# A change to a kernel

A Trainium2 kernel in raw Bass. Each change is traced through the code before it is run; then its result is given, and at the end why.

## The inputs

From the reference program:

~~~python
D_MODEL = 1024
BATCH = 1
SEQ = 1024
DEPTH = 2
GRID_W = 64
CTX_LEN = 256
W_CONV = D_MODEL
W_LRU = D_MODEL
W_EVEN = W_CONV + W_LRU
N_LRU_HEADS = 8
LRU_HEAD_DIM = W_LRU // N_LRU_HEADS
CONV_WIDTH = 31
CONV_PAD = (15, 15)
SHORT_CONV_WIDTH = 4
SHORT_CONV_PAD = (2, 1)
LRU_C = 8.0
W_POOL = 2 * D_MODEL
POOL_WINDOWS = (2, 4, 8, 16)
N_POOL_GROUPS = len(POOL_WINDOWS)
POOL_GROUP_DIM = W_POOL // N_POOL_GROUPS
N_EVEN = (DEPTH + 1) // 2
N_ODD = DEPTH // 2
RMS_EPS = 1e-6
LN_EPS = 1e-5
PLE_DIM = 256
N_MIXERS = 2
EPS = 1e-6
GLA_HEADS = 4
GLA_KEY_DIM = D_MODEL // 2
GLA_VAL_DIM = D_MODEL
GLA_DK = GLA_KEY_DIM // GLA_HEADS
GLA_DV = GLA_VAL_DIM // GLA_HEADS
GLA_GATE_RANK = 16
GLA_GATE_NORMALIZER = 16.0
GLA_CHUNK = 64
GLA_IN = 2 * GLA_KEY_DIM + 2 * GLA_VAL_DIM + GLA_GATE_RANK
FOX_HEADS = 16
FOX_WIDTH = D_MODEL
FOX_HD = FOX_WIDTH // FOX_HEADS
FOX_BLOCK = 128
FOX_IN = 4 * FOX_WIDTH + FOX_HEADS
N_GLA = (DEPTH + 1) // 2
N_FOX = DEPTH // 2
def setup_inputs(seed=0):
    out = dict(first_inputs(seed))
    for name, value in second_inputs(seed + 1).items():
        if name != "x":
            out[name + "_2"] = value
    return out
def setup_inputs(seed=0):
    import zlib
    import numpy as np
    out = dict(_drawn_inputs(seed))
    spreads = {}
    factors = {'ev_conv_b': 8.0,
     'ev_ln_g': 5.155,
     'ev_ln_b': 8.0,
     'ev_b_r': 8.0,
     'ev_b_i': 8.0,
     'od_scale': 2.907,
     'norm_mixer_2': 2.912,
     'gla_o_norm_2': 5.949,
     'fox_q_norm_2': 8.0,
     'fox_k_norm_2': 8.0,
     'ple_norm_2': 8.0,
     'final_norm_2': 2.715}
    for name, (base, spread) in spreads.items():
        noise = np.random.default_rng([zlib.crc32(name.encode()), seed]).standard_normal(out[name].shape)
        drawn = base * np.exp(spread * noise) if base else spread * noise
        out[name] = __import__('jax').numpy.asarray(drawn.astype(out[name].dtype))
    for name, factor in factors.items():
        out[name] = (out[name] * factor).astype(out[name].dtype)
    return out
~~~

## The kernel

This version passes the check below. Parts that the changes do not touch are left out, as marked.

~~~python
import numpy as np
import concourse.bass as bass
from concourse import mybir
F32, F32R, BF16 = mybir.dt.float32, mybir.dt.float32r, mybir.dt.bfloat16
ALU, ACT, AX = mybir.AluOpType, mybir.ActivationFunctionType, mybir.AxisListType
P = 128
D = 1024
T = 1024
C = 256
KT = D // P
TC = T + C
HALF = 512
TAPS, PAD = 31, 15
# ... lines 14 to 18 left out
KB = 1024
STREAMS = [
    ("w_even_in", 4, [1024, 1024, 1024, 512, 1024, 1024] * 2),
    ("w_even_out", 4, [1024] * 4),
# ... lines 23 to 27 left out
    ("w_gla_in", 4, [1024] * 6),
    ("w_gla_out", 4, [1024] * 2),
    ("w_ple_0", 8, [640, 640]),
    ("w_fox_gate", 1, [1024]),
    ("w_fox_in", 8, [1024] * 4),
# ... lines 33 to 38 stand in the diff
VEC = {}
_at = 0
for _name, _n in [("c", 16), ("mod_b", 48), ("norm_g", 16), ("conv_w", 8 * TAPS), ("conv_b", 8),
                  ("ln_g", 8), ("ln_b", 8), ("sconv_w", 32), ("sconv_b", 8), ("b_r", 16), ("b_i", 16),
                  ("lam", 16), ("od_scale", 16), ("final_g", 8), ("norm_mixer", 16), ("b_a", 4),
                  ("o_norm", 2), ("q_norm", 1), ("k_norm", 1), ("b_f", 1), ("ple_norm", 16),
                  ("final_norm", 8), ("rcount", 4 * ROW), ("ident", P), ("ones", P), ("heads", P)]:
# ... lines 46 to 48 left out
class Line:
# ... lines 50 to 55 left out
    def go(self, ins):
        ins.then_inc(self.sem, 1)
        self.k += 1
    def sync(self, back=0):
        self.eng.wait_ge(self.sem, self.base + (self.k - back))
    def repeat(self, times, steps, body):
        start = self.base + self.k
        with self.eng.Fori(0, times) as i:
            self.base, self.k = start + i * steps, 0
            body(i)
            assert self.k == steps, (self.k, steps)
        self.base, self.k = start + times * steps, 0
def build(nc, dram, out):
    base = (nc.sbuf_base + 31) // 32 * 32
    R0, R1, MISC = base + 32 * KB - 160, base + 96 * KB - 160, base + 160 * KB - 160
    assert MISC + 48 * KB <= nc.sbuf_usable_end, (MISC, nc.sbuf_usable_end)
    def sb(name, cols, at, dt=F32):
        return nc.alloc_sbuf_tensor_at("t_" + name, [P, cols], dt, offset=at)
    sems = {}
    def S(name):
        if name not in sems:
            sems[name] = nc.alloc_semaphore(name)
        return sems[name]
# ... lines 79 to 93 left out
    nsp8 = sb("nsp8", 16, sm + 640)
# ... lines 95 to 107 left out
    h_hi, h_lo = sb("h_hi", 8192, R0, F32R), sb("h_lo", 8192, R0 + 32 * KB, F32R)
    y_hi, y_lo = sb("y_hi", 8192, R1, F32R), sb("y_lo", 8192, R1 + 32 * KB, F32R)
    xr = sb("xr", 8192, MISC)
    xs_ = sb("rs", 1024, MISC + 32 * KB)
# ... lines 112 to 131 left out
    def V(name, j=0, n=1):
        return vec[:, bass.ds(VEC[name][0] + j, n)]
    ident, ones, heads = V("ident", 0, P), V("ones", 0, P), V("heads", 0, P)
    ps = nc.alloc_psum_tensor("ps", [P, 8, HALF], F32)
    def slot(s, cols=1024):
        return ps[:, 2 * s:2 * s + 2, :].rearrange("p a b -> p (a b)")[:, 0:cols]
# ... lines 138 to 140 left out
    def bank(b, lo=0, hi=HALF):
        return ps[:, b, lo:hi]
    def scratch(name, n, cols=1024):
        return nc.dram_tensor(name, [n * P, cols], F32, kind="Internal").ap()
    yb_hi_d, yb_lo_d, ga_d = scratch("yb_hi_d", 9), scratch("yb_lo_d", 9), scratch("ga_d", 8)
    x_d = scratch("x_d", 8)
    negc_d = nc.dram_tensor("negc_d", [16, 1024], F32, kind="Internal").ap()
    def tile(ap, m):
        return ap[bass.ds(m * P, P), :]
    def col(t, m, n=1024):
        return t[:, bass.ds(m * n, n)]
    first, n = {}, 0
    for name, times, widths in STREAMS:
        first[name] = n
        n += passes(name) * times * len(widths)
        assert len(widths) % 2 == 0 or times == 1
    TILES = n
    def wbuf(name, j):
        return (first[name] + j) % 2
    PHASES = ["start", "even_in", "even_out", "odd_a", "oout_a", "odd_b", "oout_b",
              "gla", "gout", "ple0", "fox", "fout", "ple1", "end"]
    def begin(eng, phase):
        k = PHASES.index(phase)
        if k:
            eng.wait_ge(S("phase_ended"), 3 * k)
    def end(eng):
# ... lines 167 to 187 stand in the diff
    pa, pb = sb("pa", 8 * 80, MISC + 40 * KB + 2560), sb("pb", 8 * 80, MISC + 40 * KB + 5120)
    qin, kin, kdec, cum, te = (sb(nm, T, MISC + 4 * i * KB) for i, nm in enumerate(["qin", "kin", "kdec", "cum", "te"]))
    vt = sb("vt", 2048, MISC + 20 * KB)
    kdt = sb("kdt", T, MISC + 28 * KB)
    att = sb("att", T, MISC + 32 * KB)
    st = sb("st", 2048, MISC + 36 * KB)
    cmask = sb("cmask", T, MISC + 44 * KB)
    alr = sb("alr", T, R1 + 60 * KB)
    osq = sb("osq", 2048, MISC)
    pair_buf = []
    for par in range(2):
        at = MISC + 16 * KB * par
        b = {nm_: sb(f"{nm_}{par}", T, at + 4 * KB * n, F32R) for n, nm_ in enumerate(["qh", "ql", "kh", "kl"])}
        b |= {nm_ + "_f": sb(f"{nm_}_f{par}", T, at + 4 * KB * n) for n, nm_ in enumerate(["qh", "ql", "kh", "kl"])}
# ... lines 202 to 221 left out
    MU = [(t, lo, min(lo + 4, t + 1)) for t in range(8) for lo in range(0, t + 1, 4)]
# ... lines 223 to 263 left out
    def _(sp):
# ... lines 265 to 275 left out
        def at_least(sem, v):
            if not isinstance(v, int) or v > 0:
                sp.wait_ge(S(sem), v)
                sp.sem_inc(S("sp_waited"), 1)
# ... lines 280 to 297 left out
        def load_tile(name, i, j, at, w, widths, before=0):
            sp.wait_ge(S("w_split"), first[name] + before + j + i * len(widths) + 1)
            if name == "w_fox_in":
                sp.sem_inc(S("sp_waited"), 1)
            b = wbuf(name, j)
            sp.dma_start(wst[b][:, 0:w],
                         dram[name][bass.ds(i * P, P), at:at + w]).then_inc(S(f"w_loaded{b}"), 16)
# ... lines 305 to 317 left out
        for name, times, widths in STREAMS:
            if name == "w_fox_in":
                fox_pair(0, widths)
                fox_pair(1, widths)
                with sp.Fori(0, times - 2) as i:
                    fox_pair(i + 2, widths)
                for c in range(2):
                    store_max(times - 1, c)
                    load_max(times - 1, c)
                continue
# ... lines 328 to 334 stand in the diff
        pool.sem_inc(S("w_split"), 2)
        pool.memset(tri[:, :], 0.0).then_inc(S("tri"), 1)
        pool.memset(idb[:, :], 0.0).then_inc(S("tri"), 1)
        pool.wait_ge(S("tri"), 2)
        pool.affine_select(out=tri[:, :], in_=tri[:, :], compare_op=ALU.is_ge, fill=-1e30, base=0,
# ... lines 340 to 342 left out
        def split_tile(name, i, j, w, widths, before):
            n = first[name] + before + j + i * len(widths)
            b = wbuf(name, j)
            if name == "w_gla_in" and j == 4:
                pool.wait_ge(S("g_att"), i + 1)
                for q in range(2):
                    pool.sem_inc(S("pool_begun"), 1)
# ... lines 350 to 356 left out
            pool.wait_ge(S("w_used"), n + 1)
            pool.sem_inc(S("pool_begun"), 1)
            pool.tensor_copy(wh[b][:, 0:w], wst[b][:, 0:w]).then_inc(S("w_high"), 1)
            pool.wait_ge(S("w_high"), n + 1)
            for q in range(4):
                c = slice(q * w // 4, (q + 1) * w // 4)
                pool.tensor_tensor(wl[b][:, c], wst[b][:, c], wh[b][:, c].bitcast(F32),
                                   ALU.subtract).then_inc(S("w_low"), 1)
            pool.wait_ge(S("w_low"), 4 * (n + 1))
            pool.sem_inc(S("w_split"), 1)
        for name, times, widths in STREAMS:
# ... lines 368 to 372 left out
    def _(pe):
# ... lines 374 to 383 left out
        def project(s, dst, hi, lo, kts=8, off=0, kt0=0, ready=None, chunks=None, start=True, stop=True,
                    ks=None):
            for k in ks or range(kts):
                w1, w2 = wtile(s, kts, off)[k]
                if ready:
                    ready(k)
                for c0, cn, o in chunks or [(0, HALF, dst[:, 0:HALF]), (HALF, HALF, dst[:, HALF:2 * HALF])]:
                    src = o[1:] if isinstance(o, tuple) else (hi, lo)
                    o = o[0] if isinstance(o, tuple) else o
                    stride = T if src[0] is not hc_hi else C
                    x1 = src[0][:, (kt0 + k) * stride + c0:(kt0 + k) * stride + c0 + cn]
                    x2 = src[1][:, (kt0 + k) * stride + c0:(kt0 + k) * stride + c0 + cn]
                    pe.matmul(o, w1, x1, start=start and k == 0, stop=False)
                    pe.matmul(o, w1, x2, start=False, stop=False)
                    last = pe.matmul(o, w2, x1, start=False, stop=stop and k == kts - 1)
            return last
        def take(name, i, j):
            per = len(next(w for nm, _, w in STREAMS if nm == name))
            pe.wait_ge(S("w_split"), first[name] + j + 3 + i * per)
# ... lines 403 to 410 left out
        def half_ready(name, c):
            return lambda k: pe.wait_ge(S("h_ready"), h_base(name, c) + k + 1)
        def half_stats(name, c):
# ... lines 414 to 416 left out
            if name == "oout_b":
                pe.matmul(bank(4 + c), ones, th(2), start=True, stop=True).then_inc(S("scaled_stats"), 1)
# ... lines 419 to 421 left out
        def out_by_halves(name, nm, ready, operand):
            base = first[nm]
            for c in range(2):
                for m in range(8):
# ... lines 426 to 432 left out
                    if t == 8:
                        project(wbuf(nm, t), None, *operand, chunks=pieces_, ready=r, ks=range(4))
                        half_stats(name, 0)
                        project(wbuf(nm, t), None, *operand, chunks=pieces_, ready=r, ks=range(4, 8))\
                            .then_inc(S("w_used"), 1)
                    else:
                        project(wbuf(nm, t), None, *operand, chunks=pieces_, ready=r).then_inc(S("w_used"), 1)
        def finish(name, after):
            pe.wait_ge(S("w_used"), first[after] + 2)
            end(pe)
            half_stats(name, 1)
        def two_tiles(name, after, tiles, evacuated):
            for c in range(2):
                evacuated(c)
                for k in range(KT):
                    for b, dst in tiles:
                        last = project(b, None, h_hi, h_lo, ks=(k,), chunks=[(c * HALF, HALF, bank(dst + c))],
                                       ready=half_ready(name, c) if b == tiles[0][0] else None)
                        if c == 1 and k == KT - 1:
                            last.then_inc(S("w_used"), 1)
                    if c == 0 and k == 1:
                        finish(name, after)
        pe.sem_inc(S("w_used"), 2)
        pe.wait_ge(S("silc"), 1)
        for c in range(NCHUNK + 1):
            if c == 3:
                stats(0, sq0)
                pe.wait_ge(S("cx_sq"), 1)
                pe.matmul(bank(5, 0, C), ones, cx_rs[:, :], start=True, stop=True).then_inc(S("cx_stats"), 1)
# ... lines 462 to 475 left out
                                        mrow[(c - 1) % 2][0:2, q * P:(q + 1) * P], ident[0:2, 0:2])
                last.then_inc(S("mod_turned"), 1)
        pe.wait_ge(S("mod_turned"), NCHUNK)
        end(pe)
        def even_head(i, q):
# ... lines 481 to 505 stand in the diff
                    pe.matmul(o, w1, u_hi[:, c0:c0 + cn], start=True, stop=False)
                    pe.matmul(o, w1, u_lo[:, c0:c0 + cn], start=False, stop=False)
                    last = pe.matmul(o, w2, u_hi[:, c0:c0 + cn], start=False, stop=True)
                if g < 3:
# ... lines 510 to 529 stand in the diff
        end(pe)
        begin(pe, "even_out")
        def out_pair(nm, i, parts, ring, tiles):
            j = 0
            for p_, (hi, lo, ready) in enumerate(parts):
                for q in range(2):
                    if p_ == 0:
                        pe.wait_ge(S(ring), 8 * out_pair.call[nm] + 2 * i + q + 1)
                    take(nm, i, j)
                    project(j % 2, slot(q), hi, lo, ready=ready if q == 0 else None, start=(p_ == 0),
                            stop=(p_ == len(parts) - 1)).then_inc(S("w_used"), 1)
                    j += 1
        out_pair.call = {"w_even_out": 0, "w_odd_out_a": 1, "w_odd_out_b": 2, "w_gla_out": 3, "w_fox_out": 4}
        for k in range(KT):
            pe.wait_ge(S("ln_sq"), k + 1)
            for b in range(2):
# ... lines 546 to 553 stand in the diff
        end(pe)
        def odd_groups(part):
            nm = "w_odd_in_" + "ab"[part]
            def group(i, chase=False):
                g = 2 * part + i
                act = lambda n: pe.wait_ge(S("o_act"), 8 * g + n)
                yev = lambda n: pe.wait_ge(S("o_y"), 4 * g + n)
                if chase:
# ... lines 562 to 564 left out
                    for k in range(KT):
                        for j in range(2):
                            last = project(j, slot(j), h_hi, h_lo, ks=(k,), ready=hready(1))
                            if k == KT - 1:
                                last.then_inc(S("w_used"), 1)
                for j in range(2 if chase else 0, 4):
                    (act, yev)[j % 2](7 + j // 2 if j % 2 == 0 else 3 + j // 2)
                    take(nm, i, j)
                    project(j % 2, slot(j), h_hi, h_lo).then_inc(S("w_used"), 1)
                for j in range(4):
# ... lines 575 to 577 left out
                    project(0, slot(a), h_hi, h_lo).then_inc(S("w_used"), 1)
# ... lines 579 to 582 left out
                    project(1, slot(b), d_hi, d_lo, kts=4).then_inc(S("w_used"), 1)
# ... lines 584 to 589 left out
            pe.wait_ge(S("w_used"), first["w_odd_out_" + "ab"[part]] + 2)
            end(pe)
        def out_phase(nm, ready, stat, after, operand=(y_hi, y_lo)):
            with pe.Fori(0, 4) as i:
                out_pair(nm, i, [(*operand, ready)], "x_added", 2)
            pe.wait_ge(S("w_used"), first[after] + 2)
# ... lines 596 to 633 left out
        def gla_head(i, begun=False):
# ... lines 635 to 663 left out
            for r in range(4):
                if r >= 2:
                    pe.wait_ge(S("g_st"), 16 * i + 4 * (r - 1) + 1)
                for c in range(4):
                    n = 4 * r + c
                    lo = 64 * (n % 2)
# ... lines 670 to 702 left out
        gla_head(0, begun=True)
# ... lines 704 to 709 left out
        def ple(r, before):
# ... lines 711 to 714 left out
            for c in range(2):
                for m in range(8):
# ... lines 717 to 734 left out
                    project(wbuf(nm, 1), None, h_hi, h_lo, kts=5, kt0=3, ready=lambda k: hr(k + 3), start=False,
                            chunks=piece).then_inc(S("w_used"), 1)
# ... lines 737 to 878 left out
    def _(act):
        line = Line(act, S("act_line"))
        A = act.activation
# ... lines 882 to 895 left out
        def squares_of(name, t, skip=()):
# ... lines 897 to 903 left out
            A(sq_half(t), xh(*divmod(t, 8)), ACT.Square).then_inc(S("half_sq"), 1)
        def half_rs2(c):
            act.wait_ge(S("rs2_in"), c + 1)
            line(A(th(3), th(3), ACT.Ln, bias=eps6[:, 0:1], scale=1.0 / D))
            A(th(3), th(3), ACT.Exp, scale=-0.5).then_inc(S("rs2"), 1)
        def half_high(name, c, k):
            n = h_base(name, c) + k
            act.wait_ge(S("n_scaled"), n + 1)
            A(hcol(h_hi, c, k), th(4 + k % 2), ACT.Copy).then_inc(S("n_high"), 1)
# ... lines 913 to 921 left out
        def high(r):
            act.wait_ge(S("stats"), r["stat"] + 1)
            rsqrt(xs_[:, :], slot(3), D, eps6).then_inc(S("rs"), 1)
            if r.get("op") is None:
                return
            for k in range(KT):
# ... lines 928 to 933 left out
                else:
                    A(col(h_hi, k), t[:, :], ACT.Copy).then_inc(S("n_high"), 1)
        act.wait_ge(S("vec_loaded"), 16)
        act.wait_ge(S("consts"), 1)
        A(silc[:, :], V("c", 0, 16), ACT.Silu).then_inc(S("silc"), 1)
        def mod_row(c):
# ... lines 940 to 942 left out
            A(mrow[c % 2][0:2, :], bank(2 + c % 2)[0:2, :], ACT.Copy).then_inc(S("mod_row"), 1)
        mod_row(0)
        mod_row(1)
        for k in range(KT):
# ... lines 947 to 949 left out
            A(squares[:, (k % 2) * T:(k % 2 + 1) * T], col(xr, k), ACT.Square).then_inc(S("x_sq"), 1)
        act.wait_ge(S("ctx_loaded"), 16)
        for k in range(KT):
            A(squares[:, (2 + k) * T:(2 + k) * T + C], ctxr[:, k * C:(k + 1) * C], ACT.Square).then_inc(S("c_sq"), 1)
        line(A(lt[0][:, :], V("lam", 0, 16), ACT.Abs))
        A(lt[0][:, :], lt[0][:, :], ACT.Exp, scale=-1.0).then_inc(S("lam_exp"), 1)
        act.wait_ge(S("stats"), 1)
        rsqrt(sq0[:, :], slot(3), D, eps6).then_inc(S("rs"), 1)
        act.wait_ge(S("cx_stats"), 1)
        rsqrt(cx_rs[:, :], bank(5, 0, C), D, eps6).then_inc(S("cx_rs"), 1)
        for c in range(2, 6):
            mod_row(c)
        for k in range(KT):
            act.wait_ge(S("n_scaled"), k + 1)
            A(col(h_hi, k), n_tmp[k % 3][:, :], ACT.Identity, bias=modv[:, 2 * k:2 * k + 1]).then_inc(S("n_high"), 1)
            if k in (2, 5, 7):
                mod_row(6 + (2, 5, 7).index(k))
        for c in range(9, NCHUNK):
            mod_row(c)
        act.wait_ge(S("c_scaled"), 1)
        A(hc_hi[:, :], ctxr[:, :], ACT.Copy).then_inc(S("c_high"), 1)
        act.wait_ge(S("c_high"), 1)
# ... lines 972 to 1042 stand in the diff
                act.wait_ge(S("ln_var"), k - 1)
            A(tmp[k % 2][:, :], col(uc, k), ACT.Square).then_inc(S("ln_sq"), 1)
        act.wait_ge(S("ln_var"), 8)
# ... lines 1046 to 1051 stand in the diff
                A(col(uc, k), col(uc, k), ACT.Silu, bias=V("ln_b", k), scale=V("ln_g", k)).then_inc(S("ln_silu"), 1)
            if 1 <= k <= KT:
                act.wait_ge(S("ya_gated"), k)
                A(col(y_hi, k - 1), col(uc, k - 1), ACT.Copy).then_inc(S("ya_high"), 1)
                if k + 1 < KT:
                    act.dma_start(tmp[(k - 1) % 2][:, :], tile(ga_d, k + 1)).then_inc(S(f"ga_loaded{(k - 1) % 2}"), 16)
            if k >= 2:
                act.wait_ge(S("ya_ready"), k - 1)
                act.dma_start(col(xr, k - 2), tile(dram["xT"], k - 2)).then_inc(S("x_in"), 16)
        def stored(m):
            act.wait_ge(S("x_new"), m + 1)
            act.dma_start(tile(x_d, m), col(xr, m)).then_inc(S("x_stored"), 16)
        with act.Fori(0, KT) as m:
            stored(m)
        act.sem_inc(S("o_act"), 8)
# ... lines 1067 to 1070 left out
        def odd_groups(part):
            nm = "w_odd_in_" + "ab"[part]
            def group(i):
                g = 2 * part + i
                w0 = first[nm] + 2
                ev = lambda ins: ins.then_inc(S("o_act"), 1)
                for j in range(4):
                    act.wait_ge(S("w_used"), w0 + j + 1 + i * 12)
# ... lines 1079 to 1084 left out
                    act.sem_inc(S("o_act"), 1)
                for j in range(4):
                    act.wait_ge(S("w_used"), w0 + 5 + 2 * j + i * 12)
# ... lines 1088 to 1093 left out
        def out_load(src):
            for k in range(KT):
                act.dma_start(col(xr, k), tile(src, k)).then_inc(S("x_in"), 16)
        begin(act, "odd_a")
        odd_groups(0)
        def out_phase(r, name, store=True):
            begin(act, name)
            out_load(x_d)
            if store:
                def stored(m):
                    act.wait_ge(S("x_new"), 8 * r + m + 1)
                    act.dma_start(tile(x_d, m), col(xr, m)).then_inc(S("x_stored"), 16)
# ... lines 1106 to 1139 left out
        def gla_head(i):
            wu = lambda n: act.wait_ge(S("w_used"), first["w_gla_in"] + 2 + n + 6 * i)
# ... lines 1142 to 1347 left out
    def _(dve):
        line = Line(dve, S("dve_line"))
        TT_, TS, STT = dve.tensor_tensor, dve.tensor_scalar, dve.scalar_tensor_tensor
# ... lines 1351 to 1356 left out
        for k in range(KT):
# ... lines 1358 to 1364 left out
            dve.sem_inc(S("x_sq_used"), 1)
        dve.sem_inc(S("sq_ready"), 1)
# ... lines 1367 to 1370 left out
        dve.sem_inc(S("cx_sq"), 1)
# ... lines 1372 to 1382 left out
        line(STT(out=lt[2][:, :], in0=lt[2][:, :], scalar=2.0, in1=lt[1][:, :], op0=ALU.mult, op1=ALU.add))
# ... lines 1384 to 1396 left out
        def normalize(stat, op, gain=None, layer=None, bufs=tmp, rs=xs_):
            dve.wait_ge(S("rs"), stat + 1)
            for k in range(KT + 2):
                if k < KT:
                    t = bufs[k % 3]
                    if k >= 3:
                        dve.wait_ge(S("h_ready"), 8 * op + k - 2)
# ... lines 1404 to 1406 left out
                if k >= 1 and k <= KT:
                    dve.wait_ge(S("n_high"), 8 * op + k)
                    t, hi, lo = bufs[(k - 1) % 3][:, :], col(h_hi, k - 1).bitcast(F32), col(h_lo, k - 1)
                    if layer is None:
                        ins = TT_(lo, t, hi, ALU.subtract)
                    else:
                        ins = STT(out=lo, in0=t, scalar=mod(layer, 0, 0, k - 1), in1=hi, op0=ALU.add, op1=ALU.subtract)
                    ins.then_inc(S("h_ready"), 1)
            dve.wait_ge(S("h_ready"), 8 * op + 8)
        normalize(0, 0, layer=0, bufs=n_tmp, rs=sq0)
        dve.wait_ge(S("cx_rs"), 1)
        c3 = ctxr[:, :].rearrange("p (k c) -> p k c", c=C)
        line(TT_(c3, c3, cx_rs[:, :].rearrange("p (o c) -> p o c", o=1).to_broadcast((P, KT, C)), ALU.mult))
        for k in range(KT):
            c = ctxr[:, k * C:(k + 1) * C]
            line.go(TS(c, c, gsc[:, 8 + k:9 + k], mod(0, 1, 0, k), ALU.mult, ALU.add))
        line.sync()
        dve.sem_inc(S("c_scaled"), 1)
        mod_layer(1)
        dve.wait_ge(S("c_high"), 1)
        line(TT_(hc_lo[:, :], ctxr[:, :], hc_hi[:, :].bitcast(F32), ALU.subtract))
        end(dve)
# ... lines 1429 to 1502 stand in the diff
            if k < KT:
                dve.wait_ge(S("ln_silu"), k + 1)
                dve.wait_ge(S(f"ga_loaded{k % 2}"), 16 * (k // 2 + 1))
                TT_(col(uc, k), col(uc, k), tmp[k % 2][:, :], ALU.mult).then_inc(S("ya_gated"), 1)
            if k >= 1:
                dve.wait_ge(S("ya_high"), k)
                TT_(col(y_lo, k - 1), col(uc, k - 1), col(y_hi, k - 1).bitcast(F32), ALU.subtract)\
                    .then_inc(S("ya_ready"), 1)
        def residual(r, gate, name, last):
            if last:
                line(dve.memset(xs_[:, :], 0.0))
            def two(i):
                for q in range(2):
                    m = 2 * i + q
                    w = first[name] + 2 + (4 * i + 3 + q if name == "w_even_out" else 2 * i + q + 1)
                    dve.wait_ge(S("w_used"), w)
                    dve.wait_ge(S("x_in"), 128 * (r + 1))
                    if gate is None:
                        TT_(col(xr, m), slot(q), col(xr, m), ALU.add).then_inc(S("x_added"), 1)
                    else:
                        STT(out=col(xr, m), in0=slot(q), scalar=gate(m), in1=col(xr, m), op0=ALU.mult,
                            op1=ALU.add).then_inc(S("x_added"), 1)
                    dve.wait_ge(S("x_added"), 8 * r + m + 3)
                    dve.sem_inc(S("x_new"), 1)
# ... lines 1527 to 1530 left out
            if last:
                dve.sem_inc(S("sq_ready"), 1)
        def p_split(r):
            dve.wait_ge(S("p_loaded"), 32 * (r + 1))
            line(dve.tensor_copy(p_hi, pf))
            TT_(p_lo, pf, p_hi.bitcast(F32), ALU.subtract).then_inc(S("p_split"), 1)
        def half_scaled(name, c, k, factor, by):
            n = h_base(name, c)
            dve.wait_ge(S("h_ready"), n + k - 1)
            STT(out=th(4 + k % 2), in0=xh(c, k), scalar=factor, in1=by, op0=ALU.mult, op1=ALU.mult)\
                .then_inc(S("n_scaled"), 1)
        def half_low(name, c, k):
            n = h_base(name, c) + k
            dve.wait_ge(S("n_high"), n + 1)
            TT_(hcol(h_lo, c, k), th(4 + k % 2), hcol(h_hi, c, k).bitcast(F32), ALU.subtract)\
                .then_inc(S("h_ready"), 1)
        def half_rs(name, c):
            dve.wait_ge(S("half_rs"), 2 * NORM[name] + c + 1)
        def half_square(name, c, m, acc, scaled=None):
# ... lines 1550 to 1557 left out
            dve.sem_inc(S("half_sq_used"), 1)
        def half_residual(name, nm, c, m, gate):
            t = 8 * c + m
            dve.wait_ge(S("w_used"), first[nm] + 2 + t + 1)
# ... lines 1562 to 1697 left out
        def gla_head(i):
            wu = lambda n: dve.wait_ge(S("w_used"), first["w_gla_in"] + 2 + n + 6 * i)
# ... lines 1700 to 1789 left out
        def next_low(n, par, j):
            B = pair_buf[par]
            raw, hi, lo = (("ql_f", "qh", "ql"), ("kl_f", "kh", "kl"))[j]
# ... lines 1793 to 1798 left out
        def maxima(n, j, like):
            t, lo, hi = MU[j]
# ... lines 1801 to 1916 left out
def _streams(a):
    w = _tiles(a["ev_w_in"][0])
    va, vg, ga, xb, gb = (w[8 * k:8 * k + 8] for k in range(5))
# ... lines 1920 to 1941 left out
    for n, src in (("w_gla_out", "gla_w_out_2"), ("w_fox_out", "fox_w_out_2")):
# ... lines 1943 to 1969 left out
    for name, (_, n) in VEC.items():
# ... lines 1971 to 1988 left out
~~~

## The check

Each version is built for the chip and then run in the instruction-level simulator with its race detector on. The run must end, and the outputs must be finite and agree with the reference within bounds. A version can fail by a data race, a semaphore race, a deadlock, NaN or inf, wrong values, a read of memory that it has not written, or a refusal by the build. The simulator fills memory that was never written with NaN and refuses most reads of bytes that still belong to an earlier tile. The race detector takes semaphore waits and drains, with what follows from them, as order. Queue order serves between TensorE's matmuls and transposes, except in the row-tile case below; on another engine it does not order a compute instruction's write after an earlier compute instruction's read, whatever the distance. It also counts as data races, when nothing orders them, two engines on one PSUM bank and 32-partition quadrant, reads included; two matmuls from different row tiles of one tiling mode into one bank and quadrant; and two Pool instructions in which different Q7 cores both read or both write the same 16 partitions, the cores being counted from each operand's start partition. A wait on an engine's compute instruction covers its earlier compute instructions. Most reads of SBUF or PSUM bytes last written under another tensor's name are refused, padding included.

## Change 1, to the kernel above

~~~diff
--- before.py
+++ after.py
@@ -33,6 +33,7 @@
     ("w_fox_out", 4, [1024] * 2),
     ("w_ple_1", 8, [640, 640]),
 ]
+EVEN_AT = [sum(STREAMS[0][2][:6 * q + j]) for q in range(2) for j in (0, 2, 1, 3, 4, 5)]
 BY_HALF = ("w_odd_out_b", "w_gla_out", "w_ple_0", "w_fox_out", "w_ple_1")
 def passes(name):
     return 2 if name in BY_HALF else 1
@@ -167,21 +168,23 @@
         eng.sem_inc(S("phase_ended"), 1)
     hc_hi, hc_lo = sb("hc_hi", 2048, R1, F32R), sb("hc_lo", 2048, R1 + 8 * KB, F32R)
     L0 = R1 + 16 * KB
-    u = sb("u", TC, L0)
+    tt = [sb("tt0", TC, L0 + 7 * 5120), sb("tt1", TC, L0)]
+    u = sb("u", TC, MISC + 32 * KB)
     u_hi, u_lo = sb("u_hi", TC, L0 + 5120, F32R), sb("u_lo", TC, L0 + 2 * 5120, F32R)
-    yb_hi, yb_lo = sb("yb_hi", T, L0 + 5120, F32R), sb("yb_lo", T, L0 + 2 * 5120, F32R)
-    a2 = sb("a2", TC, L0 + 5120)
-    gb = sb("gb", T, L0 + 2 * 5120)
+    a2 = [sb(f"sqa{d}", TC, L0 + (1 + d) * 5120) for d in range(2)]
     ra = [sb(f"ra{d}", TC, L0 + (3 + 2 * d) * 5120) for d in range(2)]
     ii = [sb(f"ii{d}", TC, L0 + (4 + 2 * d) * 5120) for d in range(2)]
-    tt = [sb("tt0", TC, L0 + 7 * 5120), sb("tt1", TC, MISC + 32 * KB)]
-    sg = sb("sg", T, L0 + 8 * 5120)
-    acc1 = sb("acc1", T, L0 + 8 * 5120 + 4096)
+    gb = sb("gb", T, L0 + 8 * 5120)
+    yb = sb("yb", T, L0 + 8 * 5120 + 4096)
+    yb_lo = sb("yb_lo", T, L0 + 8 * 5120 + 4096, F32R)
     uc = sb("uc", 8192, MISC)
     XB0, XBC = 2, 2 + T + 1 + 2
     xbp = sb("xbp", XBC + C + 1, MISC + 32 * KB + 5120)
     upad = sb("upad", T + 2 * PAD, MISC + 32 * KB + 5120 + 5152)
     assert 4 * (XBC + C + 1) <= 5152 and 5120 + 5152 + 4 * (T + 2 * PAD) <= 16 * KB
+    yb_hi = xbp[:, XB0:XB0 + T].bitcast(F32R)
+    CONV = [(j, 0) for j in range(7)] + [(j, (j + 1) % 2) for j in range(8, TAPS)] + [(7, 1)]
+    CONV.insert(7, CONV.pop())
     d_hi, d_lo = sb("d_hi", 4096, MISC, F32R), sb("d_lo", 4096, MISC + 16 * KB, F32R)
     gs = [sb(f"gs{i}", T, MISC + (32 + 4 * i) * KB) for i in range(2)]
     up = sb("up", 8 * 80, MISC + 40 * KB)
@@ -328,7 +331,8 @@
             for half in range(passes(name)):
                 with sp.Fori(0, times) as i:
                     for j, w in enumerate(widths):
-                        load_tile(name, i, j, sum(widths[:j]), w, widths, half * times * len(widths))
+                        load_tile(name, i, j, sum(widths[:j]) if name != "w_even_in" else EVEN_AT[j], w, widths,
+                                  half * times * len(widths))
         sp.wait_ge(S("out_stored"), 16 * 5)
     @block.gpsimd
     def _(pool):
@@ -481,25 +485,26 @@
             h = 2 * i + q
             j = 6 * q
             nm = "w_even_in"
-            evac = lambda n: pe.wait_ge(S("e_evac"), 8 * h + n)
+            evac = lambda n, of=0: pe.wait_ge(S("e_evac"), 8 * (h + of) + 8 + n)
             used = lambda ins: ins.then_inc(S("w_used"), 1)
-            full = lambda dst, c: [(0, HALF, dst[:, 0:HALF]), (HALF, HALF, dst[:, HALF:2 * HALF])] + \
-                ([(0, C, (c, hc_hi, hc_lo))] if c is not None else [])
-            evac(6)
+            lower, upper = (lambda sl: [(0, HALF, slot(sl)[:, 0:HALF])]), (lambda sl: [(HALF, HALF, slot(sl)[:, HALF:T])])
+            evac(7, -1)
             take(nm, i, j)
-            used(project(j % 2, slot(0), h_hi, h_lo, chunks=full(slot(0), bank(6, 0, C)),
-                         ready=lambda k: pe.wait_ge(S("h_ready"), k + 1)))
-            evac(7)
+            project(j % 2, slot(0), h_hi, h_lo, ready=lambda k: pe.wait_ge(S("h_ready"), k + 1))
+            evac(8, -1)
+            used(project(j % 2, None, None, None, chunks=[(0, C, (bank(2, 0, C), hc_hi, hc_lo))]))
             take(nm, i, j + 1)
-            used(project((j + 1) % 2, slot(1), h_hi, h_lo))
-            evac(8)
+            project((j + 1) % 2, None, h_hi, h_lo, chunks=upper(1))
+            evac(1)
+            used(project((j + 1) % 2, None, h_hi, h_lo, chunks=lower(1)))
             take(nm, i, j + 2)
+            pe.wait_ge(S("e_uc"), h + 1)
             used(project(j % 2, slot(2), h_hi, h_lo))
             take(nm, i, j + 3)
             pe.wait_ge(S("e_ul"), h + 1)
-            for g, (sl, b, wait) in enumerate([(0, 7, lambda: evac(9)), (1, 6, lambda: pe.wait_ge(S("e_va"), h + 1)),
-                                               (2, 7, lambda: evac(11)), (0, 6, lambda: evac(12))]):
-                wait()
+            for g in range(4):
+                sl, b = g % 2, 6 + g % 2
+                evac(1 + g)
                 w1 = wh[(j + 3) % 2][:, g * P:(g + 1) * P]
                 w2 = wl[(j + 3) % 2][:, g * P:(g + 1) * P]
                 for o, c0, cn in ((slot(sl)[:, 0:HALF], 0, HALF), (slot(sl)[:, HALF:T], HALF, HALF), (bank(b, 0, C), T, C)):
@@ -510,20 +515,20 @@
                     last.then_inc(S("e_gate"), 1)
             used(last)
             take(nm, i, j + 4)
-            evac(12)
-            used(project(j % 2, slot(1), h_hi, h_lo))
+            evac(5)
+            used(project(j % 2, slot(0), h_hi, h_lo))
             take(nm, i, j + 5)
-            evac(13)
-            used(project((j + 1) % 2, slot(2), h_hi, h_lo))
+            evac(6)
+            used(project((j + 1) % 2, slot(1), h_hi, h_lo))
         begin(pe, "even_in")
         with pe.Fori(0, 4) as i:
             even_head(i, 0)
             even_head(i, 1)
-        pe.wait_ge(S("e_evac"), 72)
+        pe.wait_ge(S("e_evac"), 8 * 8 + 7)
         for k in range(KT):
-            pe.wait_ge(S("e_uc"), k + 1)
+            pe.wait_ge(S("e_uc"), k + 2)
             for b in range(2):
-                last = pe.matmul(bank(6 + b), ones, uc[:, k * T + b * HALF:k * T + (b + 1) * HALF],
+                last = pe.matmul(bank(b), ones, uc[:, k * T + b * HALF:k * T + (b + 1) * HALF],
                                  start=(k == 0), stop=(k == KT - 1))
         last.then_inc(S("ln_sum"), 1)
         pe.wait_ge(S("w_used"), first["w_even_out"] + 2)
@@ -546,8 +551,13 @@
                 last = pe.matmul(bank(6 + b), ones, tmp[k % 2][:, b * HALF:(b + 1) * HALF],
                                  start=(k == 0), stop=(k == KT - 1))
             last.then_inc(S("ln_var"), 1)
+        def yb_ready(k):
+            if k < KT - 1:
+                pe.wait_ge(S("yb_loaded"), 32 + k // 4 * 32)
+            else:
+                pe.wait_ge(S("e_yl"), 8)
         with pe.Fori(0, 4) as i:
-            out_pair("w_even_out", i, [(h_hi, h_lo, lambda k: pe.wait_ge(S("yb_loaded"), 32 + k // 4 * 32)),
+            out_pair("w_even_out", i, [(h_hi, h_lo, yb_ready),
                                        (y_hi, y_lo, lambda k: pe.wait_ge(S("ya_ready"), k + 1))], "x_added", 4)
         pe.wait_ge(S("w_used"), first["w_odd_in_a"] + 2)
         stats(1)
@@ -972,71 +982,81 @@
         end(act)
         begin(act, "even_in")
         act.sem_inc(S("e_evac"), 8)
-        act.sem_inc(S("ga_stored"), 16)
-        def even_head(h):
+        def even_head(i):
+            h = 0 if i is None else i + 1
             w0 = first["w_even_in"] + 2
             wu = lambda n: act.wait_ge(S("w_used"), w0 + n + 6 * h)
             ev = lambda ins: ins.then_inc(S("e_evac"), 1)
             wu(1)
+            if i is not None:
+                act.wait_ge(S("yb_stored"), 32 * i + 32)
+            A(xbp[:, XB0:XB0 + T], slot(0), ACT.Copy)
+            A(xbp[:, XBC:XBC + C], bank(2, 0, C), ACT.Copy)
+            w, b = V("sconv_w", 8 * 2 + h), V("sconv_b", h)
+            A(u[:, 0:T], slot(0), ACT.Identity, scale=w, bias=b)
+            ev(A(u[:, T:TC], bank(2, 0, C), ACT.Identity, scale=w, bias=b))
+            wu(2)
+            act.wait_ge(S("e_uc"), h + 1)
+            ev(A(upad[:, PAD:PAD + T], slot(1), ACT.Sigmoid))
             act.wait_ge(S("e_u"), h + 1)
-            A(xbp[:, XB0:XB0 + T], slot(0), ACT.Copy)
-            ev(A(xbp[:, XBC:XBC + C], bank(6, 0, C), ACT.Copy))
-            store_yb(h)
-            act.wait_ge(S("e_u"), h + 2)
-            act.wait_ge(S("yb_stored"), 32 * h + 32)
             A(u_hi[:, :], u[:, :], ACT.Copy).then_inc(S("e_uh"), 1)
-            wu(3)
-            act.wait_ge(S("ga_stored"), 16 * h + 16)
-            ev(A(sg[:, :], slot(2), ACT.Sigmoid))
-            act.wait_ge(S("e_lru"), h + 1)
             for g in range(4):
                 d = g // 2
                 if g < 3:
                     act.wait_ge(S("e_gate"), 3 * h + g + 1)
                 else:
                     wu(4)
+                if g % 2 == 0:
+                    act.wait_ge(S("e_lru"), 3 * h + d + 1)
                 buf, bias = (ra, ii)[g % 2][d], V(("b_r", "b_i")[g % 2], 8 * d + h)
-                sl, b = ((0, 7), (1, 6), (2, 7), (0, 6))[g]
-                A(buf[:, 0:T], slot(sl), ACT.Sigmoid, bias=bias)
-                ev(A(buf[:, T:TC], bank(b, 0, C), ACT.Sigmoid, bias=bias))
+                A(buf[:, 0:T], slot(g % 2), ACT.Sigmoid, bias=bias)
+                ev(A(buf[:, T:TC], bank(6 + g % 2, 0, C), ACT.Sigmoid, bias=bias))
+            act.wait_ge(S("e_lru"), 3 * h + 3)
+            if i is not None:
+                A(yb_hi, yb[:, :], ACT.Copy).then_inc(S("e_yh"), 1)
             act.wait_ge(S("e_evac"), 8 * h + 14)
             for d in range(2):
                 line.go(A(tt[d][:, :], ra[d][:, :], ACT.Tanh, scale=sp8[:, bass.ds(8 * d + h, 1)]))
             line.sync()
             for d in range(2):
-                line(A(ra[d][:, :], ra[d][:, :], ACT.Exp, scale=nsp8[:, bass.ds(8 * d + h, 1)]))
-                if d == 1:
-                    wu(5)
-                    ev(A(gb[:, :], slot(1), ACT.Silu))
-                    wu(6)
-                    act.wait_ge(S("e_va"), h + 1)
-                    ev(A(sg[:, :], slot(2), ACT.Silu))
-                    act.wait_ge(S("e_q"), 2 * h + 1)
-                A(a2[:, :], ra[d][:, :], ACT.Square).then_inc(S("e_a2"), 1)
+                line.go(A(ra[d][:, :], ra[d][:, :], ACT.Exp, scale=nsp8[:, bass.ds(8 * d + h, 1)]))
+            for d in range(2):
+                line.sync(1 - d)
+                A(a2[d][:, :], ra[d][:, :], ACT.Square).then_inc(S("e_a2"), 1)
+            if i is not None:
+                store_yb(i)
+            wu(5)
+            ev(A(gb[:, :], slot(0), ACT.Silu))
+            wu(6)
+            if i is not None:
+                act.wait_ge(S("yb_stored"), 32 * i + 64)
+            ev(A(yb[:, :], slot(1), ACT.Silu))
             for d in range(2):
                 act.wait_ge(S("e_q"), 2 * h + d + 1)
                 A(tt[d][:, :], tt[d][:, :], ACT.Sqrt).then_inc(S("e_sqrt"), 1)
             act.wait_ge(S("e_evac"), 8 * h + 16)
-            act.dma_start(tile(ga_d, h), sg[:, :]).then_inc(S("ga_stored"), 16)
-        def store_yb(h):
-            act.wait_ge(S("e_lru"), h + 1)
-            act.dma_start(tile(yb_hi_d, h), yb_hi[:, :].bitcast(F32)).then_inc(S("yb_stored"), 16)
-            act.dma_start(tile(yb_lo_d, h), yb_lo[:, :].bitcast(F32)).then_inc(S("yb_stored"), 16)
-        line.repeat(8, 4, even_head)
+            act.dma_start(tile(ga_d, h), yb[:, :]).then_inc(S("ga_stored"), 16)
+        def store_yb(i):
+            act.wait_ge(S("e_yh"), i + 1)
+            act.dma_start(tile(yb_hi_d, i), yb_hi.bitcast(F32)).then_inc(S("yb_stored"), 16)
+            act.wait_ge(S("e_yl"), i + 1)
+            act.dma_start(tile(yb_lo_d, i), yb_lo[:, :].bitcast(F32)).then_inc(S("yb_stored"), 16)
+        act.wait_ge(S("e_lru"), 3)
+        act.sem_inc(S("yb_stored"), 32)
+        even_head(None)
+        line.repeat(7, 4, even_head)
         def load_yb(k0, k1):
             for dst, src in ((h_hi, yb_hi_d), (h_lo, yb_lo_d)):
                 act.dma_start(dst[:, k0 * T:k1 * T].bitcast(F32).rearrange("p (k t) -> p k t", k=k1 - k0),
-                              src[(k0 + 1) * P:(k1 + 1) * P, :].rearrange("(k p) t -> p k t", p=P))\
+                              src[k0 * P:k1 * P, :].rearrange("(k p) t -> p k t", p=P))\
                     .then_inc(S("yb_loaded"), 16)
         act.wait_ge(S("w_used"), first["w_even_out"] + 2)
         act.wait_ge(S("yb_stored"), 32 * 8)
         load_yb(0, KT // 2)
-        store_yb(8)
+        load_yb(KT // 2, KT - 1)
         end(act)
         begin(act, "even_out")
-        act.wait_ge(S("yb_stored"), 32 * 9)
-        load_yb(KT // 2, KT)
-        act.wait_ge(S("ga_stored"), 16 * 9)
+        act.wait_ge(S("ga_stored"), 16 * 8)
         for k in range(KT):
             act.wait_ge(S("ln_centered"), k + 1)
             if k >= 2:
@@ -1046,6 +1066,8 @@
         for k in range(2):
             act.dma_start(tmp[k][:, :], tile(ga_d, k)).then_inc(S(f"ga_loaded{k}"), 16)
         rsqrt(xs_[:, :], slot(3), D, eps5).then_inc(S("ln_rs"), 1)
+        act.wait_ge(S("e_lru"), 27)
+        A(col(h_hi, 7), yb[:, :], ACT.Copy).then_inc(S("e_yh"), 1)
         for k in range(KT + 2):
             if k < KT:
                 act.wait_ge(S("ln_scaled"), k + 1)
@@ -1429,74 +1451,94 @@
         begin(dve, "even_in")
         line.go(dve.memset(xbp[:, :], 0.0))
         line.go(dve.memset(upad[:, :], 0.0))
-        line.go(dve.memset(yb_hi[:, :].bitcast(F32), 0.0))
-        line.go(dve.memset(yb_lo[:, :].bitcast(F32), 0.0))
         line.sync()
-        dve.sem_inc(S("e_u"), 1)
-        dve.sem_inc(S("e_lru"), 1)
-        def even_head(h):
+        dve.sem_inc(S("e_lru"), 3)
+        dve.sem_inc(S("e_uc"), 1)
+        def scan(d):
+            for lo, hi, init in ((T, TC, 0.0), (0, T, tt[d][:, TC - 1:TC] if d == 0 else tt[d][:, T:T + 1])):
+                f = slice(lo, hi) if d == 0 else (slice(hi - 1, lo - 1, -1) if lo else slice(hi - 1, None, -1))
+                line(dve.tensor_tensor_scan(out=tt[d][:, f], data0=ra[d][:, f], data1=tt[d][:, f],
+                                            initial=init, op0=ALU.mult, op1=ALU.add))
+            dve.sem_inc(S("e_lru"), 1)
+        def result(h):
+            dve.wait_ge(S("ga_stored"), 16 * h + 16)
+            dve.wait_ge(S("e_evac"), 8 * h + 15)
+            line(TT_(yb[:, :], tt[0][:, 0:T], tt[1][:, 0:T], ALU.add))
+            TT_(yb[:, :], yb[:, :], gb[:, :], ALU.mult).then_inc(S("e_lru"), 1)
+        def even_head(i):
+            h = 0 if i is None else i + 1
             dve.wait_ge(S("e_evac"), 8 * h + 9)
-            for j in range(4):
+            for j in (0, 1, 3):
                 w = V("sconv_w", 8 * j + h)
                 for o, n in ((0, T), (T, C)):
                     s = xbp[:, (XB0 if o == 0 else XBC) - 2 + j:(XB0 if o == 0 else XBC) - 2 + j + n]
                     if j >= 1:
                         line.sync(1)
-                    if j == 0:
-                        line.go(TS(u[:, o:o + n], s, w, V("sconv_b", h), ALU.mult, ALU.add))
-                    else:
-                        line.go(STT(out=u[:, o:o + n], in0=s, scalar=w, in1=u[:, o:o + n], op0=ALU.mult, op1=ALU.add))
+                    line.go(STT(out=u[:, o:o + n], in0=s, scalar=w, in1=u[:, o:o + n], op0=ALU.mult, op1=ALU.add))
             line.sync()
             dve.sem_inc(S("e_u"), 1)
+            if i is not None:
+                scan(0)
             dve.wait_ge(S("e_uh"), h + 1)
             TT_(u_lo[:, :], u[:, :], u_hi[:, :].bitcast(F32), ALU.subtract).then_inc(S("e_ul"), 1)
+            if i is not None:
+                scan(1)
+                result(i)
             dve.wait_ge(S("e_evac"), 8 * h + 10)
-            TT_(upad[:, PAD:PAD + T], slot(1), sg[:, :], ALU.mult).then_inc(S("e_va"), 1)
-            dve.wait_ge(S("e_va"), h + 1)
-            for j in range(TAPS):
-                o = col(uc, h) if j % 2 == 0 else acc1[:, :]
+            dve.wait_ge(S("w_used"), first["w_even_in"] + 2 + 3 + 6 * h)
+            line(TT_(upad[:, PAD:PAD + T], slot(2), upad[:, PAD:PAD + T], ALU.mult))
+            acc, begun, last = [slot(2), slot(3)], [False, False], 0
+            for n, (j, a) in enumerate(CONV):
                 s, w = upad[:, j:j + T], V("conv_w", 8 * j + h)
-                if j == 0:
-                    line.go(TS(o, s, w, V("conv_b", h), ALU.mult, ALU.add))
-                elif j == 1:
-                    line.go(TS(o, s, w, None, ALU.mult))
+                if not begun[a]:
+                    if a == 1:
+                        dve.wait_ge(S("e_evac"), 8 * h + 14)
+                    line.go(TS(acc[a], s, w, None, ALU.mult) if a else TS(acc[a], s, w, V("conv_b", h), ALU.mult, ALU.add))
                 else:
-                    line.sync(1)
-                    line.go(STT(out=o, in0=s, scalar=w, in1=o, op0=ALU.mult, op1=ALU.add))
+                    line.sync(0 if a == last else 1)
+                    o = acc[a] if a or any(b == 0 for _, b in CONV[n + 1:]) else col(uc, h)
+                    line.go(STT(out=o, in0=s, scalar=w, in1=acc[a], op0=ALU.mult, op1=ALU.add))
+                begun[a], last = True, a
+                if n in LRU_AT:
+                    LRU_AT[n](h, i)
             line.sync()
-            TT_(col(uc, h), col(uc, h), acc1[:, :], ALU.add).then_inc(S("e_uc"), 1)
+            TT_(col(uc, h), col(uc, h), acc[1], ALU.add).then_inc(S("e_uc"), 1)
+        def times_u(h, i):
+            for d in range(2):
+                line.go(TT_(ii[d][:, :], ii[d][:, :], u[:, :], ALU.mult))
+        def low(h, i):
+            if i is not None:
+                dve.wait_ge(S("e_yh"), i + 1)
+                TT_(yb_lo[:, :], yb[:, :], yb_hi.bitcast(F32), ALU.subtract).then_inc(S("e_yl"), 1)
+        def q(h, i):
             for d in range(2):
                 dve.wait_ge(S("e_a2"), 2 * h + d + 1)
-                STT(out=tt[d][:, :], in0=a2[:, :], scalar=1.0, in1=tt[d][:, :], op0=ALU.add, op1=ALU.mult)\
+                STT(out=tt[d][:, :], in0=a2[d][:, :], scalar=1.0, in1=tt[d][:, :], op0=ALU.add, op1=ALU.mult)\
                     .then_inc(S("e_q"), 1)
-                line.go(TT_(ii[d][:, :], ii[d][:, :], u[:, :], ALU.mult))
+        def drive(h, i):
             line.sync()
             for d in range(2):
                 dve.wait_ge(S("e_sqrt"), 2 * h + d + 1)
-                line(TT_(tt[d][:, :], tt[d][:, :], ii[d][:, :], ALU.mult))
-                for lo, hi, init in ((T, TC, 0.0), (0, T, ii[d][:, TC - 1:TC] if d == 0 else ii[d][:, T:T + 1])):
-                    f = slice(lo, hi) if d == 0 else (slice(hi - 1, lo - 1, -1) if lo else slice(hi - 1, None, -1))
-                    line(dve.tensor_tensor_scan(out=ii[d][:, f], data0=ra[d][:, f], data1=tt[d][:, f],
-                                                initial=init, op0=ALU.mult, op1=ALU.add))
-            line(TT_(tt[0][:, 0:T], ii[0][:, 0:T], ii[1][:, 0:T], ALU.add))
-            dve.wait_ge(S("e_evac"), 8 * h + 15)
-            line(TT_(tt[0][:, 0:T], tt[0][:, 0:T], gb[:, :], ALU.mult))
-            line(dve.tensor_copy(yb_hi[:, :], tt[0][:, 0:T]))
-            TT_(yb_lo[:, :], tt[0][:, 0:T], yb_hi[:, :].bitcast(F32), ALU.subtract).then_inc(S("e_lru"), 1)
-        line.repeat(8, 8 + TAPS + 2 + 6 + 3, even_head)
-        dve.wait_ge(S("e_lru"), 9)
-        line.sync()
+                line.go(TT_(tt[d][:, :], tt[d][:, :], ii[d][:, :], ALU.mult))
+        LRU_AT = {7: times_u, 12: low, 18: q, 28: drive}
+        even_head(None)
+        line.repeat(7, 6 + 4 + 1 + 1 + TAPS + 4, even_head)
+        for d in range(2):
+            scan(d)
         end(dve)
         begin(dve, "even_out")
         dve.sem_inc(S("x_added"), 2)
         dve.wait_ge(S("ln_sum"), 1)
-        line(TS(xs_[:, :], slot(3), 1.0 / D, None, ALU.mult))
+        line(TS(xs_[:, :], slot(0), 1.0 / D, None, ALU.mult))
         for k in range(KT):
             TT_(col(uc, k), col(uc, k), xs_[:, :], ALU.subtract).then_inc(S("ln_centered"), 1)
+        result(7)
         dve.wait_ge(S("ln_rs"), 1)
         def scale_ln(k):
             TT_(col(uc, k), col(uc, k), xs_[:, :], ALU.mult).then_inc(S("ln_scaled"), 1)
         scale_ln(0)
+        dve.wait_ge(S("e_yh"), 8)
+        TT_(col(h_lo, 7), yb[:, :], col(h_hi, 7).bitcast(F32), ALU.subtract).then_inc(S("e_yl"), 1)
         for k in range(KT + 1):
             if k + 1 < KT:
                 scale_ln(k + 1)
~~~

### Trace

1. The diff, hunk by hunk.
 - `EVEN_AT` permutes the column order of the even_in tiles to (0,2,1,3,4,5).
 - SBUF: `tt1` moves to L0 and `u` to MISC+32K. `a2` becomes a pair over `u_hi`/`u_lo`. `gb`, `yb` and `yb_lo` take the tail of the region, `yb_hi` becomes a view of `xbp`, and `CONV` lists the taps.
 - SP: `load_tile` takes `EVEN_AT[j]`.
 - PE: new slots, evac counts and `e_uc` waits. LN sums go to banks 0 and 1, and `yb_ready` is added.
 - ACT: new evacuation order, `e_yh`, and stores one head late. Seven heads go through DRAM and head 7 goes directly to `h_hi`.
 - DVE: scans and `result` run one head late, the convolution accumulates in slots 2 and 3, and `LRU_AT` interleaves the LRU work.

2. Space. `gb` ends at 40960+4096=45056 and `yb` at 49152 from L0. L0 is R1+16K, so `yb` ends exactly at R1+64K. `u` takes 5120 bytes and `xbp` begins at +5120. Nothing overflows.

3. Weights. The widths prefix gives offsets 0, 2048, 1024, 3072, 3584, 4608, so tile j=1 is the old gate tile and j=2 the old value tile. ACT applies Sigmoid to slot(1) after `wu(2)`, and DVE multiplies slot(2) after `w_used` +3+6h. Widths match (1024, with 512 at j=3).

4. `e_evac` starts at 8. Each head adds u, sigmoid, four gates, gb and yb, which is 8. Head h thus reaches 8h+9, +10, +11..14, +15, +16.
 PE `evac(7,-1)` is 8h+7: the previous gb has left slot 0. `evac(8,-1)` frees slot 1 before bank 2 is written. The upper half goes to bank 3 while ACT reads bank 2, a different bank. The lower half waits `evac(1)`. Gates wait `evac(1..4)`: slot 0 free, slot 1 free, gate 0 out, gate 1 out. The last two projections wait gates 2 and 3. For h=0 the values are 7 and 8, met by the initial 8.

5. Can DVE's accumulators meet PE or ACT in a bank? Slot 2 is written by PE only after `e_uc` ≥ h+1 (initial 1 plus h heads). DVE overwrites it after the synced `upad` multiply. Slot 3 shares banks 6 and 7 with the gates, and its first tap waits `e_evac` 8h+14. The next head's gates come after PE's `e_uc` wait. Each STT has one PSUM input, and the final add reads only acc[1] from PSUM. Legal and separate.

6. `CONV`. After the insert, entry n has tap n: 0–6 on acc 0, 7 and 8 on acc 1, 9 on acc 0, alternating to 29 on acc 0 and 30 on acc 1. Each of the 31 taps occurs once. n=29 writes `uc`.
 Syncs: n=8 uses sync(0), also covering `times_u`. n=9 uses sync(1), which covers 6. After `drive`, n=29 with sync(1) leaves out only the second drive op and covers 27. n=30 with sync(1) leaves out 29 and covers 28. `line.sync()` precedes the last add.
 The step count is 6+4+1+1+31+4=47, as declared. ACT counts 4.

7. `e_lru`: initial 3, then three per finished head. In head h, scan(0) gives 3h+1, scan(1) 3h+2, `result` 3h+3. ACT rewrites `ra[0]`/`ii[0]` after 3h+1, `ra[1]`/`ii[1]` after 3h+2, and `tt` after 3h+3. The end is 3+21+2+1=27, matching ACT's wait. Initial states use `tt[0][TC-1]` and `tt[1][T]`, the last elements of the synced context scans.

8. `u` and `xbp`. Is `u` rewritten while `times_u` reads it? ACT's `e_q` waits in head h-1 follow n=18, after n=7, so that read is covered. Tap 2 starts at XB0 exactly, so the Identity with sconv_w row 2 equals the removed tap. Taps 0, 1 and 3 read pads 0, 1, 1026–1028 and 1285, zeroed by the memset and never hit by `yb_hi` (2..1025). ACT rewrites `xbp` only after `yb_stored` 32i+32, meaning the stores up to head i-1 are done; the `yb_hi` write follows `e_lru` 3h+3, after the taps.

9. `yb`. `result(i)` waits `ga_stored` 16i+16, so the ga DMA of head i has finished reading. ACT copies to `yb_hi`. DVE `low` waits `e_yh` i+1 and writes `yb_lo` in place. Both DMAs finish (32i+64) before the next Silu into `yb`. The DMA reads the name last written. `a2` over `u_hi`/`u_lo` is written after `wu(4)`, so PE has read them. `u_lo` is rewritten after `e_uh`, which follows ACT's `e_q` waits.

10. Cycle of waits? In head h, DVE needs `e_evac` 9, `e_uh`, the previous head's `ga_stored`, `e_evac` 14 at n=7, `e_yh` at 12, `e_a2` at 18 and `e_sqrt` at 28. ACT needs `e_lru` 3h+3 (before n=0), then `e_yl` (n=12), then `e_q` (n=18). Each is produced before its producer blocks on the other. Besides `w_split` and `h_ready`, PE needs only `e_uc` of the previous head, `e_ul`, and evacs already possible. No cycle.

11. Tail. `yb_stored` reaches 32+7·32=256=32·8. LN sums wait `e_uc` up to 9 and `e_evac` 71, the gb read of head 7. In even_out `x_added` is raised before DVE reads slot 0. Can PE overwrite it? PE first waits every `ln_sq`, which follows `ln_centered`, after the synced read. Closed. `result(7)` needs `ga_stored` 128 (8·16). `e_yh` and `e_yl` reach 8. PE's k=7 waits `e_yl` 8, which covers both h columns.
 `yb` overlays `y_lo` column 7. That write waits `ya_high` 8, whose chain goes through `ya_gated` 8, issued after DVE's last read of `yb`. `tt`, `gb` and `ra` under y are read in `result(7)` or earlier, before any `ya_gated`.

12. `yb_loaded`: four DMAs share one semaphore and PE waits for 32 first. The Trainium skill's DMA page warns that a later DMA's early increments can fill such a count. Before the change the second pair was likewise issued without a wait on the first; only a phase boundary and `yb_stored` stood between. The new code issues them back to back, so the early wait has the same form with less distance. PE reaches it only after the whole LN chain up to its own variance matmuls. This stays a small semaphore-race risk.

13. Weighing. Counts, banks, WAR chains and names close. The riskiest new access is DVE's accumulation in slot 3 over the gate banks, closed by `dve.wait_ge(S("e_evac"), 8 * h + 14)`. The remaining doubt is `yb_loaded` in step 12. The forecast is that the version passes.

Verdict before the run: it passes the check (chance of passing: 80 in 100).

### Result

The version failed with a semaphore race.

~~~text
SemaphoreRace: PE (I-3525) waits for semaphore $145 yb_loaded >= 32, which can be met by Activation (I-11538) (incremented it to 16), Activation (I-11539) (incremented it to 32) and also by Activation (I-11540) (incremented it to 48), Activation (I-11541) (incremented it to 64): on hardware the wait may pass after either.
~~~

## Trying a fix

Step 12 found this: PE's `yb_loaded >= 32` is the k < 4 wait; I-11538 and I-11539 are the first `load_yb` pair, I-11540 and I-11541 the second, unordered. Waiting for all four increments, 64, leaves no alternative and keeps both loads early.

~~~diff
--- before.py
+++ after.py
@@ -554,5 +554,5 @@
         def yb_ready(k):
             if k < KT - 1:
-                pe.wait_ge(S("yb_loaded"), 32 + k // 4 * 32)
+                pe.wait_ge(S("yb_loaded"), 64)
             else:
                 pe.wait_ge(S("e_yl"), 8)
~~~

Four DMAs of 16 make exactly 64, so PE passes only when both halves of `h_hi` and `h_lo` columns 0 to 6 have landed, and no further increment can stand in. Both pairs are issued before `end(act)`, without needing PE, so no cycle of waits arises. No count or address changes. The remaining risk is another fault behind this message; the printed `yb_stored`, `ga_stored` and `e_yl` counts close. Chance of passing: 85 in 100.

The patched version passed the check.

The run confirms that a wait for all four increments removes the race and hides no other fault from this check; the patched version was not run on a chip. The patch cures the fault with more order than needed: columns 0 to 3 now also wait for the second pair, which gives up the two-step start. "without needing PE" is false: `act.wait_ge(S("w_used"), first["w_even_out"] + 2)` precedes both loads, and PE raises `w_used`. It does so before its own wait on `yb_loaded`, so there is still no cycle.

## Why change 1 failed

The Trainium skill's DMA page decides it: each engine of a DMA posts its own increments, so a later DMA can fill a count meant for an earlier one. Before the change, `store_yb(8)` and the wait for `32 * 9` likely gave the order, each store's strongly ordered increment landing after earlier writes of its SDMA engine. By that page a chip could let PE read unlanded columns.

The trace in hindsight. Step 12 had the fault and the right warning, then dismissed it with "Before the change the second pair was likewise issued without a wait on the first" and called it "a small semaphore-race risk". Step 13 kept it only as the remaining doubt, behind the slot 3 accumulation.

That premise was not checked, and the conclusion "the early wait has the same form with less distance" is false: the version before the change passes the check with that same wait for 32. The store and its wait, which the diff removes, were issued and awaited after the first loads, so the wait could cover them. "only a phase boundary and `yb_stored` stood between" named the likely protection and treated it as nothing.

"PE reaches it only after the whole LN chain" is elapsed time, not order on `yb_loaded`. Step 11 counted the `yb_stored` total of 256 correctly but did not note that those stores precede all four loads and so cannot order the pairs. The patched version needs no order between the pairs, because its one wait counts both.

To carry over. When a wait's value counts only the first of two groups of increments on one semaphore, check that the second group's increments are ordered after that wait or after the first group's own. A change that removes a wait from between the groups can take that order away, and long work before the wait does not by itself replace it.
